# Latent attention, gated linear attention, sparse attention and key-selected experts

A Trainium2 kernel in Tile, and a series of changes to it. Each change is traced through the code, then its result is given.

The kernel runs in three phases: latent attention, a block that mixes gated linear attention with top-128 sparse attention, and an expert layer whose entries are picked by product keys. The fp32 operands of most products are split into a high and a low F32R part, and `mm3` issues three matmuls per such product into one PSUM bank. The PE order is fixed by `manual_schedule`, while in `phase_b` the other engines are scheduled by tracked dependencies on tiles. In the sparse attention of `phase_b`, `attend()` issues one score per turn and the surrounding loop pulls projection units out of the generator `fl` between turns. Large tiles share tag `X`, matmul outputs share tag `bank`, and the keys and queries of the sparse heads share seven `qk` slots.

## The inputs

The reference program's inputs, by name, type and shape:

~~~text
x: float32 [1, 512, 1024]
l0_norm: float32 [1024]
l0_w_in: float32 [1024, 1728]
l0_q_norm: float32 [384]
l0_w_uq: float32 [384, 1536]
l0_kv_norm: float32 [256]
l0_w_ukv: float32 [256, 2048]
l0_w_out: float32 [1024, 1024]
l1_norm: float32 [1024]
l1_w_in: float32 [1024, 4096]
l1_conv_w: float32 [3, 3072]
l1_conv_b: float32 [3072]
l1_filt_w1: float32 [33, 64]
l1_filt_b1: float32 [64]
l1_filt_w2: float32 [64, 64]
l1_filt_b2: float32 [64]
l1_filt_w3: float32 [64, 64]
l1_filt_b3: float32 [64]
l1_filt_w4: float32 [64, 4096]
l1_filt_freq: float32 [64]
l1_filt_bias: float32 [2, 1024]
l1_w_out: float32 [1024, 1024]
final_norm: float32 [1024]
c_2: float32 [1, 1024]
w_ada_2: float32 [1, 1024, 6144]
b_ada_2: float32 [1, 6144]
norm1_g_2: float32 [1, 1024]
w_in_2: float32 [1, 1024, 7000]
gla_w_gate_up_2: float32 [1, 16, 512]
gla_b_gate_2: float32 [1, 512]
gla_norm_g_2: float32 [1, 1024]
dsa_kv_norm_g_2: float32 [1, 256]
dsa_w_uk_2: float32 [1, 8, 128, 256]
dsa_w_uv_2: float32 [1, 8, 256, 128]
w_branch_a_2: float32 [1, 1024, 1024]
w_branch_b_2: float32 [1, 1024, 1024]
w_out_2: float32 [1, 1024, 1024]
norm2_g_2: float32 [1, 1024]
peer_w_q_2: float32 [1, 1024, 2048]
peer_sub_keys_1_2: float32 [1, 128, 128]
peer_sub_keys_2_2: float32 [1, 128, 128]
peer_u_2: float32 [1, 16384, 1024]
peer_v_2: float32 [1, 16384, 1024]
final_norm_g_2: float32 [1024]
~~~

## The kernel

This version passes the check below. Parts that the changes do not touch are left out, as marked.

~~~python
import math
from contextlib import ExitStack
import numpy as np
import concourse.bass as bass
import concourse.tile as tile
from concourse import mybir
F32 = mybir.dt.float32
F32R = mybir.dt.float32r
I32 = mybir.dt.int32
U32 = mybir.dt.uint32
AF = mybir.ActivationFunctionType
OP = mybir.AluOpType
AX = mybir.AxisListType
PSUM = bass.MemoryType.PSUM
S = 512
D = 1024
KD = D // 128
EPS = 1e-6
NEG = -3.0e38
MARK = -3.4e38
BIG = -1.0e30
TD = 384
NE = 16384
NA = 28
ACT_G, POOL_U = (), (3,)
POOL_A = True
LAG = 4
PAIRS = ((0, 1, 16), (1, 1, 8), (2, 1, 5), (3, 1, 4), (4, 1, 3), (5, 3, 2), (8, 8, 1))
VEC = {}
_n = 0
for _name, _w in (("l0_norm", 8), ("q_norm", 3), ("kv_norm", 2), ("final_norm", 8), ("norm1", 8),
                  ("dsa_kv", 2), ("gla_norm", 8), ("norm2", 8), ("b_gate", 4), ("b_ada", 48)):
    VEC[_name] = _n
    _n += _w
NVEC = _n
class Build:
    def __init__(self, tc, ins, out, dbg=None, upto=9):
        self.tc, self.nc, self.i, self.out = tc, tc.nc, ins, out
        self.dbg = dbg or {}
        self.upto = upto
        self.late, self.after = [], []
    def t(self, pool, shape, tag, dt=F32, bufs=None, name=None):
        kw = {} if bufs is None else {"bufs": bufs}
        return pool.tile(list(shape), dt, name=name or tag, tag=tag, **kw)
    def bank(self, name="bank"):
        return self.ps.tile([128, 512], F32, name=name, tag="bank")
    def s2(self, dt=F32, shape=(128, 512), name="s2"):
        return self.ab.tile(list(shape), dt, name=name, tag="s2", bufs=8)
    def col(self, shape=(128, 1), dt=F32):
        return self.cp.tile(list(shape), dt, name="col", tag="col", bufs=24)
    def two_halves(self, name):
        t = [self.xp.tile([128, 2, 8, 256], F32R, name=f"{name}{n}", tag="X") for n in range(2)]
        return [t[0][:, 0], t[1][:, 0]], [t[0][:, 1], t[1][:, 1]]
    def vec(self, name, j):
        c = VEC[name] + j
        return self.vecs[:, c:c + 1]
    def split(self, hi, lo, src, pool=False):
        nc = self.nc
        nc.scalar.activation(hi, src, AF.Copy)
        e = nc.gpsimd if pool else nc.vector
        e.tensor_tensor(lo, src, hi.bitcast(F32), op=OP.subtract)
    def mm3(self, ps, wh, wl, ah, al, first, last):
        mm = self.nc.tensor.matmul
        mm(ps, wh, ah, start=first, stop=False)
        mm(ps, wh, al, start=False, stop=False)
        mm(ps, wl, ah, start=False, stop=last)
    def wraw(self, ap, shape):
        raw = self.ab.tile([128] + list(shape), F32, name="wr", tag="wr", bufs=2)
        self.nc.sync.dma_start(out=raw, in_=ap)
        return raw
    def wload(self, ap, shape, pool=False, raw=None):
        if raw is None:
            raw = self.wraw(ap, shape)
        hi = self.ab.tile([128] + list(shape), F32R, name="wh", tag="wh", bufs=3)
        lo = self.ab.tile([128] + list(shape), F32R, name="wl", tag="wl", bufs=3)
        self.split(hi, lo, raw, pool)
        return hi, lo
    def rsqrt(self, ps, scale, eps_col):
        nc = self.nc
        w = ps.shape[1]
        sd = self.s2(name="sd")[:, :w]
        nc.scalar.activation(sd, ps, AF.Sqrt, bias=eps_col, scale=scale)
        r = self.s2(name="rstd")[:, :w]
        nc.vector.reciprocal(r, sd)
        return r
    def square_sum(self, n):
        nc, acc, ps = self.nc, [], self.bank()
        def product(x, hs, start, stop):
            self.late.append(lambda: nc.tensor.matmul(ps[:, hs], self.ones, x, start=start, stop=stop))
        def add(j, sq, hs=slice(0, 512)):
            if n < 4:
# ... lines 92 to 101 left out
            elif j == 0:
                acc.append(sq)
            else:
                nc.gpsimd.tensor_tensor(acc[0][:, hs], acc[0][:, hs], sq, op=OP.add)
        return ps, add
    def run_late(self, k):
        if k in (2, 5):
            for _ in range((len(self.late) + 1) // 2 if k == 2 else len(self.late)):
                self.late.pop(0)()
    def proj_halves(self, W, hi, lo, evict):
# ... lines 112 to 114 left out
        for j, hss in steps:
# ... lines 116 to 125 left out
            evict(j, hs, ps[:, hs])
    def proj_units(self, W, c0, n, hi, lo, evict, kt=KD, pool=False, raw=None, halves=0):
        ws = [self.wload(W[c0 + j], [kt, 128], pool) for j in range(halves)]
        pss = [self.bank() for _ in ws]
        for hf in range(2):
            hs = slice(256 * hf, 256 * hf + 256)
            for j, ((wh, wl), ps) in enumerate(zip(ws, pss)):
                for k in range(kt):
                    self.mm3(ps[:, hs], wh[:, k], wl[:, k], hi[:, k, hs], lo[:, k, hs], k == 0, k == kt - 1)
                    if not hf:
                        self.run_late(k)
                if hf:
                    evict(j, ps)
                yield
        for j in range(halves, n):
            wh, wl = self.wload(W[c0 + j], [kt, 128], pool and not (raw is not None and j < 2), raw if j == 0 else None)
            ps = self.bank()
            for k in range(kt):
                self.mm3(ps, wh[:, k], wl[:, k], hi[:, k], lo[:, k], k == 0, k == kt - 1)
                self.run_late(k)
                if k == 3:
                    yield
            evict(j, ps)
            yield
    def proj(self, *a, **k):
        for _ in self.proj_units(*a, **k):
            pass
    def flush(self):
        late, self.late = self.late, []
        for f in late:
            f()
    def save(self, name, ap):
        if name in self.dbg:
            self.nc.sync.dma_start(out=self.dbg[name], in_=ap)
    def run(self):
        tc, nc = self.tc, self.nc
        with ExitStack() as es:
            es.enter_context(tc.manual_schedule(engines={mybir.EngineType.PE}))
            pool = lambda name, **k: es.enter_context(tc.tile_pool(name=name, reuse_waits="tile", **k))
# ... lines 165 to 169 left out
            with tc.tile_pool(name="pa", bufs=1, reuse_waits="tile") as self.pa:
# ... lines 171 to 173 left out
            with tc.tile_pool(name="pb", bufs=1, reuse_waits="tile") as self.pb:
# ... lines 175 to 177 left out
            with tc.tile_pool(name="pc", bufs=1, reuse_waits="tile") as self.pc:
                self.phase_c(x3)
    def big(self, dt=F32, name="X"):
        return self.xp.tile([128, 8, 512], dt, name=name, tag="X")
    def consts(self):
        nc, i = self.nc, self.i
        c = self.cp
        self.vecs = c.tile([128, NVEC], F32, name="vecs")
        nc.sync.dma_start(out=self.vecs, in_=i["vecs"])
        self.ones = c.tile([128, 128], F32, name="ones")
        nc.vector.memset(self.ones, 1.0)
        self.eps = c.tile([128, 1], F32, name="eps")
        nc.vector.memset(self.eps, EPS)
        self.eps2 = c.tile([128, 1], F32, name="eps2")
        nc.vector.memset(self.eps2, EPS * EPS)
        self.one = c.tile([128, 1], F32, name="one")
        nc.vector.memset(self.one, 1.0)
    def late_consts(self):
        nc, i = self.nc, self.i
        self.ada_start()
        self.cos = self.pa.tile([128, 512], F32, name="cos", tag="cos", bufs=1)
        self.sin = self.pa.tile([128, 512], F32, name="sin", tag="sin", bufs=1)
        nc.sync.dma_start(out=self.cos, in_=i["cos"])
        nc.sync.dma_start(out=self.sin, in_=i["sin"])
        self.ident = self.cp.tile([128, 128], F32, name="ident")
        nc.sync.dma_start(out=self.ident, in_=i["ident"])
    def ada_start(self):
        nc, i = self.nc, self.i
        crep = self.pa.tile([128, 1024], F32, name="crep", tag="wa", bufs=2)
        nc.sync.dma_start(out=crep, in_=bass.AP(tensor=i["c"].tensor, offset=i["c"].offset,
                                                ap=[[0, 128], [1, 1024]]))
        self.sc = self.pa.tile([128, 1024], F32, name="sc", tag="sc", bufs=1)
        nc.scalar.activation(self.sc, crep, AF.Silu)
        self.ada = [self.cp.tile([128, n], F32, name=f"ada{n}") for n in (16, 32)]
        self.ada_raw = [self.cp.tile([128, n], F32, name=f"ada_raw{n}") for n in (16, 32)]
    def ada_cols(self, j0, j1):
        nc, i = self.nc, self.i
        with self.tc.high_priority(offset=-600):
            for j in range(j0, j1):
                w = self.pa.tile([128, 1024], F32, name="wada", tag="wa", bufs=2)
                nc.sync.dma_start(out=w, in_=i["w_adaT"][j * 128:(j + 1) * 128, :])
                junk = self.pa.tile([128, 1024], mybir.dt.bfloat16, name="junk", tag="junk", bufs=1)
                nc.vector.scalar_tensor_tensor(junk, w, 1.0, self.sc, op0=OP.mult, op1=OP.mult,
                                               accum_out=self.adac(j, self.ada_raw))
    def adac(self, j, t=None, n=1):
        t = t or self.ada
        return t[0][:, j:j + n] if j < 16 else t[1][:, j - 16:j - 16 + n]
    def ada_end(self, part):
        nc = self.nc
# ... lines 227 to 231 left out
        if part:
            n2 = self.vecs[:, VEC["norm2"]:VEC["norm2"] + 8]
            self.a2 = self.cp.tile([128, 8], F32, name="a2")
            nc.vector.scalar_tensor_tensor(self.a2, self.adac(32, n=8), 1.0, n2, op0=OP.add, op1=OP.mult)
            return
        self.a1 = self.cp.tile([128, 8], F32, name="a1")
# ... lines 238 to 241 left out
    def phase_a(self):
# ... lines 243 to 268 left out
                def first():
                    nonlocal r0
                    for f in late0:
                        f()
                    r0 = self.rsqrt(s0, 1.0 / D, self.eps)
                    self.late_consts()
                    ev_c(0, ps)
# ... lines 276 to 290 left out
        def ev_g(j, ps):
            z = self.s2(name="z")
            nc.vector.tensor_tensor(z, ps, r0, op=OP.mult)
            nc.scalar.activation(sg[:, j], z, AF.Silu)
            self.ada_cols(6 + 2 * j, 8 + 2 * j)
# ... lines 296 to 298 left out
        c2 = self.pa.tile([128, 2, 512], F32R, name="c2", tag="c2")
# ... lines 300 to 305 left out
        kph = self.pa.tile([128, 512], F32R, name="kph", tag="kph", bufs=1)
        kpl = self.pa.tile([128, 512], F32R, name="kpl", tag="kpl", bufs=1)
# ... lines 308 to 312 left out
        def project(pair):
            wrh, wrl = self.wload(i["w_ur"][pair], [3, 128], True)
            kvh, kvl = self.wload(i["w_ukv"][pair], [2, 512], True)
            pr = self.bank()
            for k in range(3):
                self.mm3(pr, wrh[:, k], wrl[:, k], ch[k], cl[k], k == 0, k == 2)
            t1, t2 = self.s2(name="t1"), self.s2(name="t2")
            for b in range(4):
                nc.scalar.activation(t2[32 * b:32 * b + 32], pr[32 * (b ^ 1):32 * (b ^ 1) + 32], AF.Copy)
            nc.vector.tensor_tensor(t1, pr, self.cos, op=OP.mult)
            nc.vector.tensor_tensor(t2, t2, self.sin, op=OP.mult)
            nc.vector.tensor_tensor(t1, t1, t2, op=OP.add)
            qst = []
            for a in range(2):
                q = self.qk("qst")
                h_ = slice(64 * a, 64 * a + 64)
                l_ = slice(64 - 64 * a, 128 - 64 * a)
                nc.scalar.activation(q[h_], t1[h_], AF.Copy)
                nc.vector.tensor_tensor(q[l_], t1[h_], q[h_].bitcast(F32), op=OP.subtract)
                qst.append(q)
            yield
            vh = self.pa.tile([128, 4, 256], F32R, name="vh", tag="v", bufs=4)
            vl = self.pa.tile([128, 4, 256], F32R, name="vl", tag="v", bufs=4)
            for sj in range(4):
                ps = self.bank()
                sl = slice(128 * sj, 128 * sj + 128)
                for k in range(2):
                    self.mm3(ps[:, :256], ch[3 + k][:, sl], cl[3 + k][:, sl], kvh[:, k, 256:], kvl[:, k, 256:],
                             k == 0, k == 1)
                self.split(vh[:, sj], vl[:, sj], ps[:, :256])
                yield
            wqh, wql = self.wload(i["w_uq"][pair], [3, 256], True)
            for a in range(2):
                cs = slice(128 * a, 128 * a + 128)
                pk = self.bank()
                for k in range(2):
                    self.mm3(pk, kvh[:, k, cs], kvl[:, k, cs], ch[3 + k], cl[3 + k], k == 0, k == 1)
                kh, kl = self.qk("kh"), self.qk("kl")
                self.split(kh, kl, pk)
                yield
                pq = self.bank()
                for k in range(3):
                    self.mm3(pq, wqh[:, k, cs], wql[:, k, cs], ch[k], cl[k], k == 0, k == 2)
                qh, ql = self.qk("qh"), self.qk("ql")
                self.split(qh, ql, pq)
                st[pair, a] = [qh, ql, kh, kl, vh[:, :, cs], vl[:, :, cs], qst[a]]
                yield
        def attend():
            turns, sums = [], []
            for hd in range(8):
                qh, ql, kh, kl, vh, vl, qst = st[hd // 2, hd % 2]
                po = self.bank()
                for half in range(2):
                    ph = self.pa.tile([128, 4, 256], F32R, name="ph", tag="pT", bufs=4)
                    pl = self.pa.tile([128, 4, 256], F32R, name="pl", tag="pT", bufs=4)
                    for u in range(2):
                        ts_ = slice(256 * half + 128 * u, 256 * half + 128 * u + 128)
                        sc = self.bank()
                        self.mm3(sc, qh[:, ts_], ql[:, ts_], kh, kl, True, False)
                        nc.tensor.matmul(sc, qst[:, ts_], kph, start=False, stop=False)
                        nc.tensor.matmul(sc, qst[:, ts_], kpl, start=False, stop=True)
                        p = self.probs(sc, 512, 192 ** -0.5)
                        yield
                        if sums and sums[0][0] <= 4 * hd + 2 * half + u:
                            sums.pop(0)[1]()
                        turns.append(lambda p=p, ph=ph, pl=pl, u=u: self.turn(p, 512, ph, pl, u))
                        if len(turns) > 2:
                            turns.pop(0)()
                    sums.append((4 * hd + 2 * half + 4, lambda po=po, ph=ph, pl=pl, half=half, hd=hd, vh=vh, vl=vl:
                                 weigh(po, ph, pl, half, hd, vh, vl)))
            yield
            for f in turns[:1]:
                f()
            sums.pop(0)[1]()
            yield
            turns[1]()
            yield
            sums.pop(0)[1]()
        def weigh(po, ph, pl, half, hd, vh, vl):
            hs = slice(256 * half, 256 * half + 256)
            for sj in range(4):
                self.mm3(po[:, hs], vh[:, sj], vl[:, sj], ph[:, sj], pl[:, sj], sj == 0, sj == 3)
            og = self.s2(name="og")[:, :256]
            nc.vector.tensor_tensor(og, po[:, hs], sg[:, hd, hs], op=OP.mult)
            self.split(o[0][half][:, hd], o[1][half][:, hd], og)
        def fill():
            for pair in range(1, 4):
                yield from project(pair)
# ... lines 401 to 411 left out
        fe = self.cp.tile([128, 8], F32, name="fe")
# ... lines 413 to 415 left out
        def ev_o(j, hs, ps):
            n = hs.stop - hs.start
            xr = self.ab.tile([128, n], F32, name="xr", tag="xr", bufs=1)
# ... lines 419 to 432 left out
        def norm(hs):
            if hs.start == 0:
                self.ada_end(0)
                self.hh, self.hl = self.big(F32R, "hh"), self.big(F32R, "hl")
            self.modulate(x1, self.a1, 0, self.rsqrt(s2[:, hs], 1.0 / D, self.eps2), hs)
# ... lines 438 to 450 left out
    def warm(self, ap):
        self.nc.scalar.activation(self.col(), ap, AF.Sqrt, scale=0.0)
# ... lines 453 to 475 left out
    def qk(self, name):
        return self.pa.tile([128, 512], F32R, name=name, tag="qk", bufs=16)
# ... lines 478 to 490 left out
    def turn(self, p, w, ph, pl, u):
        tr = self.bank()
        n = w // 128
        for sj in range(n):
            self.nc.tensor.transpose(tr[:, 128 * sj:128 * sj + 128], p[:, 128 * sj:128 * sj + 128], self.ident)
        us = slice(128 * u, 128 * u + 128)
        self.split(ph[:, :n, us], pl[:, :n, us], tr.rearrange("p (s t) -> p s t", t=128)[:, :n])
    def phase_b(self):
        nc, i, tc = self.nc, self.i, self.tc
        hh, hl = self.hh, self.hl
        W = i["w_b"]
        pb = self.pb
        Y = lambda name, dt=F32: pb.tile([128, 8, 512], dt, name=name, tag="Y", bufs=2)
        ckv = pb.tile([128, 4, 512], F32R, name="ckv")
        ch, cl = [ckv[:, 0], ckv[:, 1]], [ckv[:, 2], ckv[:, 3]]
        sel = [pb.tile([128, 256], F32, name="sel0")] + [
            pb.tile([128, 128 * (t + 1)], F32, name=f"sel{t}") for t in range(1, 4)]
        dist = pb.tile([128, 896], F32, name="dist")
# ... lines 509 to 513 left out
        with tc.tile_pool(name="pg", bufs=1, reuse_waits="tile") as pg:
            g2 = lambda name, dt=F32: pg.tile([128, 512], dt, name=name, tag="g2", bufs=15)
            sp = g2("sp")
            iwT = pg.tile([128, 4, 8], F32, name="iwT")
# ... lines 518 to 520 left out
            m64 = pg.tile([128, 128], U32, name="m64")
            nc.sync.dma_start(out=m64, in_=i["m64"])
            la = []
            at = [pg.tile([128, 512], F32, name=f"at{n}") for n in range(1)]
# ... lines 525 to 542 left out
            def iw_turn():
                tr = self.bank()
                for tt in range(4):
                    nc.tensor.transpose(tr[:, 64 * tt:64 * tt + 64], sp[:64, 128 * tt:128 * tt + 128],
                                        self.ident[:64, :64])
                nc.scalar.activation(iwT, tr[:, :256].rearrange("p (t c) -> p t c", c=64)[:, :, 32:40], AF.Copy,
                                     scale=8.0 ** -0.5)
            def ev_i(j, ps):
                if j == 0:
                    nc.scalar.activation(sp, ps, AF.Copy)
                    self.late.append(iw_turn)
                elif j == 1:
                    self.split(ikh, ikl, ps)
                elif j < 4:
                    nc.scalar.activation(raw[j - 2], ps, AF.Copy)
                    sq = self.s2(name="sq")
                    nc.scalar.activation(sq, ps, AF.Square)
                    self.late.append(lambda: nc.tensor.matmul(sums, self.ones, sq, start=(j == 2), stop=(j == 3)))
                else:
                    for a in range(2):
                        st = g2("st", F32R)
                        h_ = slice(64 * a, 64 * a + 64)
                        l_ = slice(64 - 64 * a, 128 - 64 * a)
                        nc.scalar.activation(st[h_], ps[h_], AF.Copy)
                        nc.vector.tensor_tensor(st[l_], ps[h_], st[h_].bitcast(F32), op=OP.subtract)
                        f = lambda st=st, a=a: index_scores(st, 2 * (j - 4) + a)
                        self.late.append(lambda f=f: self.late.append(f))
            self.proj(W, 0, 8, hh, hl, ev_i, pool=True, halves=3)
            rs = []
            for n in (64, 128):
                f = self.s2(name="rsf")
                nc.sync.dma_start(out=f, in_=i[f"rs{n}"])
                rs.append(pg.tile([128, 512], mybir.dt.bfloat16, name=f"rs{n}"))
# ... lines 576 to 590 left out
            def ev_qk(j, ps):
                t = g2("gqk")
                nc.scalar.activation(t, ps, AF.Copy, scale=(128 ** -0.5 if j % 2 == 0 else 1.0))
                qk[j] = t
            def gqk(h):
                def ev(j, ps):
                    ev_qk(2 * h + j, ps)
                yield from self.proj_units(W, 8 + 2 * h, 2, hh, hl, ev)
            for _ in gqk(0):
                pass
            rk = self.rsqrt(sums, 1.0 / 256, self.eps)
            for j in range(2):
# ... lines 603 to 606 left out
            for h in range(4):
                bs = [self.bank() for _ in range(4)]
                for kk in range(2):
                    wh, wl = self.wload(i["w_gv"][h, kk], [4, 256])
                    for tt in range(4):
                        ts_ = slice(128 * tt, 128 * tt + 128)
                        for k in range(4):
                            self.mm3(bs[tt][:, :256], hh[:, 4 * kk + k, ts_], hl[:, 4 * kk + k, ts_], wh[:, k], wl[:, k],
                                     kk == 0 and k == 0, kk == 1 and k == 3)
                for tt in range(4):
                    nc.scalar.activation(gv[:, tt, 256 * h:256 * h + 256], bs[tt][:, :256], AF.Copy)
                if h == 0:
                    self.flush()
            silu = {}
            def ev_r(j, ps):
                t = self.s2(name="silu")
                nc.scalar.activation(t, ps, AF.Silu)
                silu[j] = t
            def fill():
                for h in range(4):
                    if h < 3:
                        yield from gqk(h + 1)
                    def ev(j, ps, h=h):
                        ev_r(2 * h + j, ps)
                    yield from self.proj_units(W, 16 + 2 * h, 2, hh, hl, ev)
            c4 = lambda t: t.rearrange("p (b c) -> p b c", c=128)
            c8 = lambda t: t.rearrange("p (b c) -> p b c", c=64)
            ready = {}
            def decays(h):
                q, k = qk[2 * h], qk[2 * h + 1]
                T = 1.0 / 16
# ... lines 638 to 645 left out
                dec = pg.tile([128, 4], F32, name="dec", tag="dec", bufs=2)
                for t, src, sc, by, e in ((qd, b6, T, q, nc.vector), (ki, b6, -T, k, nc.vector),
# ... lines 648 to 650 left out
                    if t is q2:
                        nc.scalar.activation(dec, c4(q2)[:, :, 127], AF.Copy)
                    e.tensor_tensor(t, t, by, op=OP.mult)
                ready[h] = qd, ki, ke, q2, k2, dec
            def gla(h):
# ... lines 656 to 660 left out
                kt = g2("kt")
                nc.scalar.activation(kt[:, :384], p3[:, :384], AF.Copy)
                for n in range(4):
                    ns = slice(128 * n, 128 * n + 128)
# ... lines 665 to 669 left out
                nc.vector.copy_predicated(c4(a), m64[:, None, :].to_broadcast([128, 4, 128]), c4(p1))
                nc.scalar.activation(c4(a)[:64, :, 64:], c4(p2)[:64, :, 64:], AF.Copy)
                yield
                kv = [self.bank(), self.bank()]
                hs = slice(256 * h, 256 * h + 256)
# ... lines 675 to 677 left out
                S_ = [pg.tile([128, 256], F32, name="S_", tag="S_", bufs=3) for _ in range(3)]
                nc.scalar.activation(S_[0], kv[0][:, :256], AF.Copy)
                for n in (1, 2):
                    nc.vector.scalar_tensor_tensor(S_[n], S_[n - 1], dec[:, n:n + 1],
                                                   kv[n // 2][:, 256 * (n % 2):256 * (n % 2) + 256],
                                                   op0=OP.mult, op1=OP.add)
                yield
                yield
                po = [self.bank(), self.bank()]
                for vt in range(2):
# ... lines 688 to 695 left out
                for vt in range(2):
                    nc.scalar.activation(sq[vt], po[vt], AF.Square)
                yield
                ss = self.bank()
                for vt in range(2):
                    nc.tensor.matmul(ss, self.ones, sq[vt], start=(vt == 0), stop=(vt == 1))
                r = self.rsqrt(ss, 1.0 / 256, self.eps)
                for vt in range(2):
# ... lines 704 to 706 left out
                    if j not in silu:
                        next(fl)
                    nc.vector.tensor_tensor(o, o, silu[j], op=OP.mult)
                    self.split(ogh[:, j], ogl[:, j], o)
                yield
            fl = fill()
            decays(0)
            while 3 not in qk:
                next(fl)
            for h in range(4):
                for n, _ in enumerate(gla(h)):
                    if n == 0 and h < 3:
                        while 2 * h + 3 not in qk:
                            next(fl)
                        decays(h + 1)
                    next(fl, None)
                    if n % 2:
                        next(fl, None)
            for _ in fl:
                pass
        for tt in (1, 2, 3):
            w = 128 * (tt + 1)
            s = sel[tt]
            cm = self.ab.tile([128, 128], F32, name="cm", tag="xr", bufs=1)
            nc.sync.dma_start(out=cm, in_=i["cm"])
            nc.vector.tensor_tensor(s[:, w - 128:], s[:, w - 128:], cm, op=OP.add)
            for _ in range(16):
                m8 = self.cp.tile([128, 8], F32, name="m8", tag="m8", bufs=4)
                nc.vector.max(m8, s)
                nc.vector.match_replace(s, m8, s, MARK)
            nc.vector.tensor_scalar(s, s, -3.2e38, BIG, op0=OP.is_gt, op1=OP.mult)
            self.save(f"sel{tt}", s)
        sgb = self.big(name="sgb")
        t1 = Y("t1")
        def ev_b(j, ps):
            nc.scalar.activation(sgb[:, j], ps, AF.Sigmoid)
        self.proj(W, 32, 8, hh, hl, ev_b)
        for j in range(8):
            sg = self.s2(name="sga")
            def ev_z(_, ps):
                nc.scalar.activation(sg, ps, AF.Sigmoid)
            def ev_a(_, ps):
                nc.vector.tensor_tensor(t1[:, j], ps, sg, op=OP.mult)
            self.proj(W, 24 + j, 1, hh, hl, ev_z)
            self.proj(i["w_ba"], j, 1, ogh, ogl, ev_a)
        self.save("t1", t1)
        odh, odl = self.big(F32R, "odh"), Y("odl", F32R)
        with tc.tile_pool(name="pd", bufs=1, reuse_waits="tile") as pd:
            st = {}
            qkt = lambda name: pd.tile([128, 512], F32R, name=name, tag="qk", bufs=7)
            def project(pair):
                wh, wl = self.wload(i["w_uk"][pair], [2, 512], True)
                vh = pd.tile([128, 4, 256], F32R, name="vh", tag="v", bufs=4)
                vl = pd.tile([128, 4, 256], F32R, name="vl", tag="v", bufs=4)
                for sj in range(4):
                    ps = self.bank()
                    sl = slice(128 * sj, 128 * sj + 128)
                    for k in range(2):
                        self.mm3(ps[:, :256], ch[k][:, sl], cl[k][:, sl], wh[:, k, 256:], wl[:, k, 256:], k == 0, k == 1)
                    self.split(vh[:, sj], vl[:, sj], ps[:, :256])
                    yield
                for a in range(2):
                    cs = slice(128 * a, 128 * a + 128)
                    pk = self.bank()
                    for k in range(2):
                        self.mm3(pk, wh[:, k, cs], wl[:, k, cs], ch[k], cl[k], k == 0, k == 1)
                    kh, kl = qkt("kh"), qkt("kl")
                    self.split(kh, kl, pk)
                    st[pair, a] = [kh, kl, vh[:, :, cs], vl[:, :, cs]]
                    yield
                    def ev_q(_, ps):
                        qh, ql = qkt("qh"), qkt("ql")
                        self.split(qh, ql, ps)
                        st[pair, a] += [qh, ql]
                    yield from self.proj_units(W, 40 + 2 * pair + a, 1, hh, hl, ev_q)
            def attend():
                turns, sums = [], []
                for hd in range(8):
                    while len(st.get((hd // 2, hd % 2), ())) < 6:
                        next(fl)
                    kh, kl, vh, vl, qh, ql = st[hd // 2, hd % 2]
                    po = self.bank()
                    for half in range(2):
                        ns = 2 * half + 2
                        ph = pd.tile([128, ns, 256], F32R, name="ph", tag=f"pT{half}", bufs=2)
                        pl = pd.tile([128, ns, 256], F32R, name="pl", tag=f"pT{half}", bufs=2)
                        if half:
                            for t in (ph, pl):
                                nc.gpsimd.memset(t[:, 3, :128].bitcast(F32), 0.0)
                        for u in range(2):
                            tt = 2 * half + u
                            w = max(256, 128 * (tt + 1))
                            ts_ = slice(128 * tt, 128 * tt + 128)
                            sc = self.bank()
                            self.mm3(sc[:, :w], qh[:, ts_], ql[:, ts_], kh[:, :w], kl[:, :w], True, True)
                            bias = self.s2(name="bias")
                            nc.gpsimd.tensor_scalar(bias[:, :w], dist[:, 384 - 128 * tt:384 - 128 * tt + w],
                                                    -(2.0 ** -(hd + 1)), 1.0, op0=OP.mult, op1=OP.mult)
                            nc.gpsimd.tensor_tensor(bias[:, :w], bias[:, :w], sel[tt][:, :w], op=OP.add)
                            nc.vector.scalar_tensor_tensor(bias[:, :w], sc[:, :w], 128 ** -0.5, bias[:, :w],
                                                           op0=OP.mult, op1=OP.add)
                            p = self.probs(bias, w, 1.0)
                            yield
                            if sums and sums[0][0] <= 4 * hd + tt:
                                sums.pop(0)[1]()
                            turns.append(lambda p=p, w=w, ph=ph, pl=pl, u=u: self.turn(p, w, ph, pl, u))
                            if len(turns) > 2:
                                turns.pop(0)()
                        sums.append((4 * hd + 2 * half + 4, lambda po=po, ph=ph, pl=pl, half=half, hd=hd, vh=vh, vl=vl:
                                     weigh(po, ph, pl, half, hd, vh, vl)))
                yield
                turns[0]()
                sums.pop(0)[1]()
                yield
                turns[1]()
                yield
                sums.pop(0)[1]()
            def weigh(po, ph, pl, half, hd, vh, vl):
                hs = slice(256 * half, 256 * half + 256)
                n = 2 * half + 2
                for sj in range(n):
                    self.mm3(po[:, hs], vh[:, sj], vl[:, sj], ph[:, sj], pl[:, sj], sj == 0, sj == n - 1)
                if half:
                    self.split(odh[:, hd], odl[:, hd], po)
            def fill():
                for pair in range(4):
                    yield from project(pair)
            fl = fill()
            for n, _ in enumerate(attend()):
                next(fl, None)
                if n % 2:
                    next(fl, None)
        yy = self.two_halves("y")
        def ev_y(j, ps):
            y = self.s2(name="y")
            nc.vector.tensor_tensor(y, ps, sgb[:, j], op=OP.mult)
            nc.vector.tensor_tensor(y, y, t1[:, j], op=OP.add)
            for hf in range(2):
                self.split(yy[0][hf][:, j], yy[1][hf][:, j], y[:, 256 * hf:256 * hf + 256])
        self.proj(i["w_bb"], 0, 8, odh, odl, ev_y)
        x3 = self.big(name="x3")
        ss, add = self.square_sum(8)
        def ev_3(j, hs, ps):
            n = hs.stop - hs.start
            xr = self.ab.tile([128, n], F32, name="xr", tag="xr", bufs=1)
            nc.sync.dma_start(out=xr, in_=self.x2d[:, j, hs])
            x = x3[:, j, hs]
            nc.vector.scalar_tensor_tensor(x, ps, self.adac(16 + j), xr, op0=OP.mult, op1=OP.add)
            sq = self.s2(name="sq")[:, :n]
            nc.scalar.activation(sq, x, AF.Square)
            add(j, sq, hs)
            if j == 3:
                self.warm(x[:, :1])
            if j == 7:
                self.late.append(lambda: norm(hs))
        def norm(hs):
            if hs.start == 0:
                self.hh, self.hl = self.big(F32R, "h2h"), self.big(F32R, "h2l")
            self.modulate(x3, self.a2, 24, self.rsqrt(ss[:, hs], 1.0 / D, self.eps), hs)
        self.proj_halves(i["w_out"], *yy, ev_3)
        self.save("x3", x3)
        return x3
    def phase_c(self, x3):
        nc, i, tc, pc = self.nc, self.i, self.tc, self.pc
        hh, hl = self.hh, self.hl
        NT = TD // 128
        gd = tc.dram_tile([TD // 32, 128, 128, 32], F32, name="gates_d")
        x3d = tc.dram_tile([4, 128, 1024], F32, name="x3_d")
        sub = pc.tile([128, 2, 128], F32, name="sub")
        nc.sync.dma_start(out=sub, in_=i["subT"])
        iota = pc.tile([128, 128], F32, name="iota")
        nc.sync.dma_start(out=iota, in_=i["iota"])
        idr = pc.tile([128, 128], F32R, name="idr")
        nc.scalar.activation(idr, self.ident, AF.Copy)
        vals = pc.tile([128, 4, 2, 8, 16], F32, name="vals")
        idxs = pc.tile([128, 4, 2, 8, 16], U32, name="idxs")
        coef = pc.tile([128, 128], F32, name="coef")
        sidx = pc.tile([128, 2, 128], I32, name="sidx")
        at = {}
        def a_units(j):
            wh, wl = au.pop(j, None) or self.wload(i["u"][j], [8, 128], True)
            ps = self.bank()
            for k in range(8):
                self.mm3(ps[:, :TD], wh[:, k], wl[:, k], hh[:, k, :TD], hl[:, k, :TD], k == 0, k == 7)
                if k == 2 and early:
                    au[j + 1] = self.wload(i["u"][j + 1], [8, 128], True)
                yield
            a = pc.tile([128, TD], F32, name="a", tag="a", bufs=NA + 1)
            nc.scalar.activation(a, ps[:, :TD], AF.Gelu)
            at[j] = a
        with tc.tile_pool(name="p1", bufs=1, reuse_waits="tile") as p1:
            def key_scores(q, h, side, S_):
                ps = self.bank()
                for tt in range(4):
                    nc.tensor.matmul(ps[:, 128 * tt:128 * tt + 128], q[:, 128 * tt:128 * tt + 128], sub[:, side],
                                     start=True, stop=True)
                nc.scalar.activation(S_[:, :, side], ps.rearrange("p (t n) -> p t n", n=128), AF.Copy)
                for tt in range(4):
                    self.top16(S_[:, tt, side], vals[:, tt, side, h], idxs[:, tt, side, h])
            S_ = {}
            def ev_q(j, ps):
                h = j // 2
                if j % 2 == 0:
                    S_[h] = p1.tile([128, 4, 2, 128], F32, name="S_", tag="S_", bufs=3)
                q = self.s2(name="q")
                nc.scalar.activation(q, ps, AF.Copy)
                self.late.append(lambda: key_scores(q, h, j % 2, S_[h]))
            self.proj(i["w_q"], 0, 16, hh, hl, ev_q, pool=True, halves=3)
            x3t = [None] * 4
            for tt in range(4):
                t = p1.tile([128, 1024], F32, name="x3t", tag="S_", bufs=3)
                for hf in range(2):
                    ps = self.bank()
                    for k in range(4):
                        nc.tensor.transpose(ps[:, 128 * k:128 * k + 128], x3[:, 4 * hf + k, 128 * tt:128 * tt + 128],
                                            self.ident)
                    nc.scalar.activation(t[:, 512 * hf:512 * hf + 512], ps, AF.Copy)
                nc.scalar.dma_start(out=x3d[tt], in_=t)
            self.flush()
        early, au = True, {0: self.wload(i["u"][0], [8, 128], True)}
        def ahead():
            for j in range(NE // 128):
                yield from a_units(j)
        al = ahead()
        self.pulled = 0
        def pull(n):
            for _ in range(n):
                next(al, None)
                self.pulled += 1
        with tc.tile_pool(name="p2", bufs=1, reuse_waits="tile") as p2:
# ... lines 937 to 940 left out
            for tt in range(NT):
# ... lines 942 to 944 left out
                T = p2.tile([128, 4, 128], F32, name="T", tag="T", bufs=3)
                nc.scalar.activation(T[:, :3], ps[:, :384].rearrange("p (n t) -> p n t", t=128), AF.Copy)
                nc.scalar.activation(T[:, 3], ps[:, :128], AF.Copy, scale=-1.0)
                Ts.append(T)
            def one_hots(g):
                T, t0 = Ts[g // 32], 4 * (g % 32)
                o1 = p2.tile([128, 4, 128], F32, name="o1", tag="o1", bufs=3)
                o2 = p2.tile([128, 4, 128], F32, name="o2", tag="o2", bufs=3)
                if g % 4 in ACT_G:
                    for u in range(4):
                        nc.scalar.activation(o1[:, u], iota, AF.Abs, bias=T[:, 3, t0 + u:t0 + u + 1])
                    nc.scalar.activation(o1, o1, AF.Relu, bias=self.one, scale=-1.0)
                else:
                    nc.vector.tensor_tensor(o1, iota[:, None, :].to_broadcast([128, 4, 128]),
                                            T[:, 0, t0:t0 + 4].unsqueeze(2).to_broadcast([128, 4, 128]),
                                            op=OP.is_equal)
                for u in range(4):
                    e = nc.gpsimd if u in POOL_U else nc.vector
                    e.tensor_scalar(o2[:, u], iota, T[:, 1, t0 + u:t0 + u + 1], T[:, 2, t0 + u:t0 + u + 1],
                                    op0=OP.is_equal, op1=OP.mult)
                return o1, o2
            oh = {0: one_hots(0)}
            for c in range(TD // 32):
                gb = self.xp.tile([128, 128, 32], F32, name="gb", tag="X")
                for g in range(8 * c, 8 * c + 8):
# ... lines 970 to 977 left out
                    nc.scalar.activation(gb[:, :, gs:gs + 4].rearrange("p j t -> p t j"),
                                         ps.rearrange("p (t j) -> p t j", j=128), AF.Copy)
                nc.scalar.dma_start(out=gd[c], in_=gb)
            ia, ib, gt = self.choose(3, 1, vals, idxs)
# ... lines 982 to 985 left out
        spx = self.xp.tile([128, 4, 1024], F32, name="spx", tag="X")
        h2t, ysp, rep, fg = [spx[:, n] for n in range(4)]
        rows = self.xp.tile([128, 4, 1024], F32, name="rows", tag="X")
        for hf in range(2):
            ps = self.bank()
            for k in range(4):
                for n, part in enumerate((hh, hl)):
                    nc.tensor.matmul(ps[:, 128 * k:128 * k + 128], part[:, 4 * hf + k, TD:], idr,
                                     start=(n == 0), stop=(n == 1))
            nc.scalar.activation(h2t[:, 512 * hf:512 * hf + 512], ps, AF.Copy)
        with tc.tile_pool(name="p3", bufs=1, reuse_waits="tile") as p3:
            Y = [self.bank() for _ in range(2 * NT)]
            G = {}
            asp = p3.tile([128, 128], F32, name="asp")
            def gather(e):
                table = i["u_rows"] if e < 128 else i["v"].rearrange("j p d -> (j p) d")
                r = rows[:, e % 4]
                ix = sidx[:, e // 128, e % 128:e % 128 + 1]
                nc.gpsimd.indirect_dma_start(out=r, out_offset=None, in_=table,
                                             in_offset=bass.IndirectOffsetOnAxis(ap=ix, axis=0))
                return e, r
            def sparse(e, r):
                if e < 128:
                    junk = p3.tile([128, 1024], mybir.dt.bfloat16, name="junk", tag="junk", bufs=1)
# ... lines 1010 to 1016 left out
                if e == 0:
                    nc.vector.tensor_scalar(ysp, r, coef[:, 0:1], None, op0=OP.mult)
                else:
                    nc.vector.scalar_tensor_tensor(ysp, r, coef[:, e:e + 1], ysp, op0=OP.mult, op1=OP.add)
            ws = {}
            def weights(j, pool=False):
                if j % 4 == 0:
                    G[j // 4] = p3.tile([128, TD // 32, 128], F32, name="G", tag="G", bufs=2)
                    nc.sync.dma_start(out=G[j // 4], in_=gd[:, :, j:j + 4].rearrange("c p j t -> p c (j t)"))
                w = p3.tile([128, TD], F32, name="w", tag="w", bufs=2)
                c = lambda t: t.rearrange("p (c t) -> p c t", t=32)
                nc.vector.tensor_tensor(c(w), c(at.pop(j)), G[j // 4][:, :, 32 * (j % 4):32 * (j % 4) + 32],
                                        op=OP.mult)
                wh = p3.tile([128, TD], F32R, name="wwh", tag="wwh", bufs=2)
                wl = p3.tile([128, TD], F32R, name="wwl", tag="wwl", bufs=2)
# ... lines 1032 to 1034 left out
            def finish(tt):
                t, xt = rows[:, tt], xts[:, tt]
                if tt == 3:
                    nc.vector.tensor_tensor(t, ysp, rep, op=OP.mult)
                else:
                    for n in range(2):
                        ns = slice(512 * n, 512 * n + 512)
# ... lines 1042 to 1050 left out
            NJ = NE // 128
# ... lines 1052 to 1055 left out
            for j in range(NJ):
# ... lines 1057 to 1080 left out
                if j == last:
                    xts = self.xp.tile([128, 4, 1024], F32, name="xts", tag="X")
# ... lines 1083 to 1087 left out
                if j == last + 2:
                    assert es == 256 and not got
                    for hf in range(2):
                        ps = self.bank()
                        for k in range(4):
                            dg = p3.tile([128, 128], F32, name="dg", tag="dg", bufs=2)
# ... lines 1094 to 1102 left out
    def top16(self, s, v, ix):
        nc = self.nc
        for n in range(2):
            m = v[:, 8 * n:8 * n + 8]
            nc.vector.max(m, s)
            nc.vector.max_index(ix[:, 8 * n:8 * n + 8], m, s)
            if n == 0:
                nc.vector.match_replace(s, m, s, MARK)
    def choose(self, t0, n, vals, idxs):
        nc = self.nc
        def lt(shape, name, dt=F32, tag=None):
            return self.p2.tile([128, n] + list(shape), dt, name=name, tag=tag or name, bufs=1)
# ... lines 1115 to 1187 left out
def _cols(v):
    v = np.asarray(v).reshape(-1, 128)
    return v.T
def _chunks(w, cw=128):
    k, n = w.shape
    return np.ascontiguousarray(w.reshape(k // 128, 128, n // cw, cw).transpose(2, 1, 0, 3))
def layout(g):
    A = np.asarray
# ... lines 1196 to 1238 left out
def kernel(**inputs):
# ... lines 1240 to 1243 left out
    ins = {n[3:]: nc.dram_tensor(n, a.shape, mybir.dt.from_np(a.dtype), kind="ExternalInput").ap()
           for n, a in arrays.items()}
    out = nc.dram_tensor("out_0", (S, D), F32, kind="ExternalOutput").ap()
# ... lines 1247 to 1251 left out
~~~

## The check

Each version is built for the chip and then run in the instruction-level simulator with its race detector on. The run must end, and the outputs must be finite and agree with the reference within bounds. A version can fail by a data race (a PSUM bank conflict among them), a semaphore race, a deadlock, NaN or inf, wrong values, a read of memory that it has not written, or a refusal by the build. The simulator fills memory that was never written with NaN and refuses most reads of bytes that still belong to an earlier tile. Tile gives a tile its slot at its first write; tiles of one tag take their slots in the order in which the code first writes them, while other ready work may be reordered; a deadlock over slots is found when the kernel is built.

## Change 1, to the kernel above

~~~diff
--- before.py
+++ after.py
@@ -25,6 +25,7 @@
 ACT_G, POOL_U = (), (3,)
 POOL_A = True
 LAG = 4
+ZB, RT = (0, 1, 7), (1.5, 1.1)
 PAIRS = ((0, 1, 16), (1, 1, 8), (2, 1, 5), (3, 1, 4), (4, 1, 3), (5, 3, 2), (8, 8, 1))
 VEC = {}
 _n = 0
@@ -739,8 +740,7 @@
         sgb = self.big(name="sgb")
         t1 = Y("t1")
         def ev_b(j, ps):
-            nc.scalar.activation(sgb[:, j], ps, AF.Sigmoid)
-        self.proj(W, 32, 8, hh, hl, ev_b)
+            nc.scalar.activation(sgb[:, j], ps, AF.Copy)
         for j in range(8):
             sg = self.s2(name="sga")
             def ev_z(_, ps):
@@ -831,11 +831,17 @@
             def fill():
                 for pair in range(4):
                     yield from project(pair)
+                    if pair:
+                        c = sum(ZB[:pair - 1])
+                        yield from self.proj_units(W, 32 + c, ZB[pair - 1], hh, hl, lambda j, ps, c=c: ev_b(c + j, ps))
             fl = fill()
             for n, _ in enumerate(attend()):
-                next(fl, None)
-                if n % 2:
+                for _ in range(int((n + 1) * RT[n >= 24]) - int(n * RT[n >= 24])):
                     next(fl, None)
+            for _ in fl:
+                pass
+            for n in range(2):
+                nc.scalar.activation(sgb[:, 4 * n:4 * n + 4], sgb[:, 4 * n:4 * n + 4], AF.Sigmoid)
         yy = self.two_halves("y")
         def ev_y(j, ps):
             y = self.s2(name="y")
~~~

The change moves the eight `sgb` projection units from before the `t1` loop into `fill()`, evicts them with `AF.Copy`, repaces the pulls with `RT`, and applies the sigmoid after the drain. Two things are to be checked: whether `sgb` and `odh` can each get an `X` slot at their first writes in the new order, and whether the `ZB` offsets write every column of `sgb` before the sigmoid reads it.

`hh` and `hl` are read by every unit on `W`, so they keep two `X` slots until `fl` ends. In the kernel above, pair 3 reads them after `sgb` is evicted and after `weigh` has written `odh`, so the tag has at least four slots. Here `odh` is first written after turn 6, the key `4 * hd + 2 * half + 4` of head 0's second half, and `sgb` by pull 32, after turn 16. The live set is `hh`, `hl`, `odh` and `sgb`, which is four. The two tiles of `yy` are written by `ev_y`, whose matmuls stand behind the drain in PE order, when `hh` and `hl` have had their last read.

`sum(ZB[:1])` is 0 and `sum(ZB[:2])` is 1. Pair 1 adds no unit, pair 2 writes column 0 from `W[32]`, and pair 3 writes columns 1 to 7 from `W[33]` to `W[39]`. `fill()` yields 40 + 16 = 56 times; head 0 takes 7, `RT` gives 36 + 12, and `for _ in fl:` takes the last. Up to turn 23 the rate 1.5 pulls as the kernel above does, and after it fewer, so no `qk` or `v` tile is asked for earlier than there. The two activations then cover columns 0 to 3 and 4 to 7, once each.

Verdict: it passes the check.

Result: the version passed the check.

## Change 2, to the kernel above

~~~diff
--- before.py
+++ after.py
@@ -831,6 +831,7 @@
             def fill():
                 for pair in range(4):
                     yield from project(pair)
+                yield from self.proj_units(W, 32, 8, hh, hl, ev_b)
             fl = fill()
             for n, _ in enumerate(attend()):
                 next(fl, None)
~~~

The change appends a second run of the eight `sgb` projection units to `fill()`, after all four pairs, and keeps the earlier `self.proj` call. Two things are to be checked: whether every column of `sgb` holds the sigmoid of its projection when `ev_y` reads it, however far `fl` is pulled, and whether the added units get their `bank`, `wh` and `wl` slots in the fixed PE order.

`ev_b` evicts with `AF.Sigmoid`, and the kept `self.proj(W, 32, 8, hh, hl, ev_b)` writes all eight columns before the `t1` loop. An added unit computes from the same `W[32 + j]`, `hh` and `hl` and writes the same column; nothing reads `sgb` in between. A column thus holds one sigmoid whether or not its unit is pulled. All are pulled: `fill()` yields 56 times against 7 + 35 + 17 = 59 pulls.

Only a unit's own `split` and matmuls read its `wh` and `wl`, and units run one after another, so none of the three slots waits on a later unit. The first added unit is pull 41, after turn 22. Heads 5 and 6 then fill the seven `qk` slots until turn 23, so the banks of head 6's query and head 7's key and query stay held, with head 4's `po` a fourth. Turn 22's score needs a fifth beside those in the kernel above too. Once `sc` is drained the unit takes that fifth; `weigh` then lets `po` drain, and turn 23 gets its bank. The unit's eviction needs no new slot.

Verdict: it passes the check.

Result: the version passed the check.

## Change 3, to the kernel above

~~~diff
--- before.py
+++ after.py
@@ -831,6 +831,9 @@
             def fill():
                 for pair in range(4):
                     yield from project(pair)
+                    if pair:
+                        c = (0, 2, 4)[pair - 1]
+                        yield from self.proj_units(W, 32 + c, 2 if pair < 3 else 4, hh, hl, lambda j, ps, c=c: ev_b(c + j, ps))
             fl = fill()
             for n, _ in enumerate(attend()):
                 next(fl, None)
~~~

The change adds `sgb` projection units to `fill()` after pairs 1, 2 and 3, in groups of two, two and four, and keeps the earlier `self.proj` call. Two things are to be checked: whether the `qk`, `v` and `bank` slots are released in the order that the longer `fill()` needs, and whether each rewritten column of `sgb` gets the value that `ev_y` needs.

A pair yields 10 times and a unit twice, so pairs 2 and 3 now begin at pulls 25 and 39. Pull 25 follows turn 11, and pair 0's `vh` and `vl` have their last `weigh` at key 10; pull 39 follows turn 21, and pair 1's last key is 18. The four `v` slots are released in order. Head 3's `ql` comes with pull 20, after turn 8, when seven `qk` tiles are live, and waits for turn 11. Heads 5 and 7 wait in the same way for turns 19 and 27. Meanwhile one query bank and one half-done unit's bank are held, and head 1, 3 or 5's `po` makes a third until its `weigh`; the score needs one more, and `bs` alone keeps four open. Head 6 needs pull 45 where 43 are made, and `while len(st.get(` takes two more.

The groups write columns 0–1, 2–3 and 4–7 from `W[32 + c + j]` through `ev_b`. The function is `AF.Sigmoid`, applied to PSUM and not to `sgb`, so each column gets the value it already had. All 56 yields are spent by turn 31, ahead of `ev_y`.

Verdict: it passes the check.

Result: the version passed the check.

## Change 4, on top of change 1

~~~diff
--- before.py
+++ after.py
@@ -740,7 +740,8 @@
         sgb = self.big(name="sgb")
         t1 = Y("t1")
         def ev_b(j, ps):
-            nc.scalar.activation(sgb[:, j], ps, AF.Copy)
+            nc.scalar.activation(sgb[:, j], ps, AF.Sigmoid)
+        self.proj(W, 32, 8, hh, hl, ev_b)
         for j in range(8):
             sg = self.s2(name="sga")
             def ev_z(_, ps):
~~~

The change makes `ev_b` evict with `AF.Sigmoid` and restores the `self.proj` call before the `t1` loop, leaving the units in `fill()` and the activations after the drain in place. Two things are to be checked: whether `sgb` can take its `X` slot at its first write in that earlier call, and whether `sgb` holds exactly one sigmoid of its projection when `ev_y` reads it.

Column 0 of `sgb` is now first written by `self.proj(W, 32, 8, hh, hl, ev_b)`, ahead of `odh`, at the same line as in the kernel above. From head 0's second `weigh` on, the live `X` tiles named here are `hh`, `hl`, `odh` and `sgb`, four, the same set that the version it starts from holds. The slot is granted, and the tracked dependencies order every write of `sgb`.

The early call leaves sigmoid(p) in each column, p being the projection. The units in `fill()` evict through the same `ev_b`, so they store sigmoid(p) again. After `for _ in fl:` the loop `for n in range(2):` applies `AF.Sigmoid` to columns 0–3 and 4–7 of `sgb` in place. `ev_y` therefore multiplies by sigmoid(sigmoid(p)). For p = 0 the gate is 0.622 where 0.5 is due; for p = -2 it is 0.530 where 0.119 is due. No gate leaves the range 0.5 to 0.731.

`nc.vector.tensor_tensor(y, ps, sgb[:, j], op=OP.mult)` carries this into every element of `y`, and `w_out` carries it into `x3`. The outputs stay finite but disagree with the reference.

Verdict: it gives wrong values.

Result: the version gave wrong values.

~~~text
output 0 (1, 512, 1024): relative error 2.604e-02 (under 2e-2 is asked for); farthest at (0, 369, 16): 0.8617182374000549 for 0.5421832203865051
~~~
